# A change to a kernel

A Trainium2 kernel in Tile for eight cores. Each change is traced through the code before it is run; then its result is given, and at the end why.

## The inputs

From the reference program:

~~~python
D_MODEL = 1024
BATCH = 1
SEQ = 2048
DEPTH = 1
D_MIX = D_MODEL
D_HYENA = D_MIX // 2
D_POOL = D_MIX - D_HYENA
HYENA_ORDER = 2
SHORT_CONV = 3
FILTER_EMB = 33
FILTER_HIDDEN = 64
FILTER_INNER = 2
DECAY_TARGET = 1e-2
FAST_DECAY_PCT = 0.3
SLOW_DECAY_PCT = 1.5
POOL_WINDOWS = (2, 4, 8, 16)
N_POOL_GROUPS = len(POOL_WINDOWS)
POOL_GROUP = D_POOL // N_POOL_GROUPS
D_HY_STREAMS = (HYENA_ORDER + 1) * D_HYENA
D_IN_PROJ = D_HY_STREAMS + D_HYENA + 2 * D_POOL
DEEPNORM_ALPHA = (2.0 * DEPTH) ** 0.25
DEEPNORM_BETA = (8.0 * DEPTH) ** -0.25
LN_EPS = 1e-5
kernel_name = "hybrid_hyena_pool_adaln_deepnorm_encoder"
_drawn_inputs = setup_float32
def setup_float32(seed: int = 0) -> dict:
    key = jax.random.key(0)
    ks = jax.random.split(key, 21)
    f32 = jnp.float32
    def nrm(k, shape, scale):
        return jax.random.normal(k, shape, f32) * scale
    n = DEPTH
    return {
        "x": nrm(ks[0], (BATCH, SEQ, D_MODEL), 1.0),
        "c": nrm(ks[1], (BATCH, D_MODEL), 1.0),
        "w_ada": nrm(ks[2], (n, D_MODEL, 3 * D_MODEL), 0.5 * D_MODEL ** -0.5),
        "b_ada": nrm(ks[3], (n, 3 * D_MODEL), 0.02),
        "w_in": nrm(ks[4], (n, D_MODEL, D_IN_PROJ), D_MODEL ** -0.5),
        "b_in": nrm(ks[5], (n, D_IN_PROJ), 0.02),
        "conv_w": nrm(ks[6], (n, SHORT_CONV, D_HY_STREAMS), SHORT_CONV ** -0.5),
        "conv_b": nrm(ks[7], (n, D_HY_STREAMS), 0.02),
        "filt_w1": nrm(ks[8], (n, FILTER_EMB, FILTER_HIDDEN), FILTER_EMB ** -0.5),
        "filt_b1": nrm(ks[9], (n, FILTER_HIDDEN), 0.1),
        "filt_w_inner": nrm(ks[10], (n, FILTER_INNER, FILTER_HIDDEN, FILTER_HIDDEN), FILTER_HIDDEN ** -0.5),
        "filt_b_inner": nrm(ks[11], (n, FILTER_INNER, FILTER_HIDDEN), 0.1),
        "filt_w_out": nrm(ks[12], (n, FILTER_HIDDEN, HYENA_ORDER * 2 * D_HYENA),
                          FILTER_HIDDEN ** -0.5 * (SEQ / 8.0) ** -0.5),
        "filt_freq": 1.0 + nrm(ks[13], (n, FILTER_HIDDEN), 0.1),
        "hyena_bias": nrm(ks[14], (n, HYENA_ORDER, D_HYENA), 1.0),
        "pool_w": nrm(ks[15], (n, N_POOL_GROUPS, POOL_GROUP, POOL_GROUP), POOL_GROUP ** -0.5),
        "pool_scale": 1.0 + nrm(ks[16], (n, D_POOL), 0.1),
        "w_out": nrm(ks[17], (n, D_MIX, D_MODEL), D_MIX ** -0.5 * DEEPNORM_BETA),
        "b_out": nrm(ks[18], (n, D_MODEL), 0.02),
        "ln_g": 1.0 + nrm(ks[19], (n, D_MODEL), 0.05),
        "ln_b": nrm(ks[20], (n, D_MODEL), 0.02),
    }
def setup_float32(seed=0):
    import zlib
    import numpy as np
    out = dict(_drawn_inputs(seed))
    spreads = {}
    factors = {'b_in': 3.832, 'pool_scale': 8.0, 'b_out': 8.0, 'ln_b': 2.95}
    for name, (base, spread) in spreads.items():
        noise = np.random.default_rng([zlib.crc32(name.encode()), seed]).standard_normal(out[name].shape)
        drawn = base * np.exp(spread * noise) if base else spread * noise
        out[name] = jnp.asarray(drawn.astype(out[name].dtype))
    for name, factor in factors.items():
        out[name] = (out[name] * factor).astype(out[name].dtype)
    return out
def setup_inputs():
    return {k: jnp.asarray(v).astype(jnp.bfloat16) for k, v in setup_float32(0).items()}
~~~

## The kernel

This version passes the check below. Parts that the changes do not touch are left out, as marked.

~~~python
import math
from contextlib import ExitStack
import ml_dtypes
import numpy as np
import concourse.bass as bass
import concourse.tile as tile
from concourse import mybir
from concourse.libnrt import PhysicalAddress, get_dma_mask_from_physical, logical_to_physical_core_id
BF = mybir.dt.bfloat16
F32 = mybir.dt.float32
ACT = mybir.ActivationFunctionType
ALU = mybir.AluOpType
GROUPS = [list(range(8))]
L = 2048
N = 4096
MAGIC = 12582912.0
TWO_PI_DOWN = 6.283185
ALPHA = 2.0 ** 0.25
WINDOWS = (2, 4, 8, 16)
def input_shard_spec():
    cores = ("core_a", "core_b", "hbm")
    return {
        "w_ada": (None, None, cores),
        "b_ada": (None, cores),
        "hyena_bias": (None, None, cores),
        "pool_scale": (None, cores),
        "pool_w": (None, ("core_a", "core_b"), None, "hbm"),
    }
def _bf(a):
    return np.ascontiguousarray(np.asarray(a, dtype=np.float64).astype(np.float32).astype(ml_dtypes.bfloat16))
# ... lines 31 to 81 left out
    ct, st = c_.transpose(2, 0, 1), s_.transpose(2, 0, 1)
# ... lines 83 to 92 left out
        def block(ti, to, width):
            src = np.arange(128 * ti, 128 * ti + 128)[:, None]
            dst = to + np.arange(width)[None, :]
            m = ((src >= lo_[dst]) & (src < hi_[dst])) / (hi_[dst] - lo_[dst]).astype(np.float64)
            return m - (src == dst)
# ... lines 98 to 102 left out
_C = _constants()
def kernel(tc, ins, outs):
# ... lines 105 to 110 left out
    ET = mybir.EngineType
    with ExitStack() as es:
        pool = es.enter_context(tc.sbuf_pool(name="sb", bufs=1))
        pool2 = es.enter_context(tc.sbuf_pool(name="sb2", bufs=2))
        psA = es.enter_context(tc.psum_pool(name="psA", bufs=5))
        psB = es.enter_context(tc.psum_pool(name="psB", bufs=3))
        es.enter_context(tc.manual_schedule(engines={ET.SP, ET.Pool, ET.Activation, ET.PE, ET.DVE}))
        def ps(p=psA, dtype=F32):
            if dtype == BF:
                return p.tile([128, 1024], BF, tag="ps", name="psb")
            return p.tile([128, 512], F32, tag="ps", name="psf")
        def sb(shape, name, dtype=BF, tag=None):
            return pool.tile(shape, dtype, name=name, tag=tag or name)
        PADL = 2
        mats = sb([128, 1024], "mats")
        ID = mats[:, 0:128]
        FA = mats[:, 128:256]
        FU = mats[:, 256:512]
        AI = mats[:, 512:768]
# ... lines 130 to 151 left out
        def xtile(n):
            return xst[:, n, :]
        def load_x(n):
            for h in range(2):
                nc.sync.dma_start(out=xtile(n)[:, 512 * h:512 * h + 512], in_=x[0, 128 * n:128 * n + 128, 512 * h:512 * h + 512])
# ... lines 157 to 207 left out
        drA = nc.dram_tensor("drA", [2, 32, 4096], BF)
        zz = sb([128, 2, 1024], "zz", tag="zz")
        U = pool.tile([128, 8, 1024], BF, tag="bigA", name="U")
        Ug = pool.tile([128, 2, 8, 512], BF, tag="bigB", name="Ug")
        junk = sb([1, 2], "junk")
        uown = sb([128, 2, 8, 64], "uown", tag="yp")
        def xt_mm(n):
            px = ps(psA, BF)
            for k in range(8):
                nc.tensor.transpose(px[:, 128 * k:128 * k + 128], xtile(n)[:, 128 * k:128 * k + 128], ID)
            return px
        def xt_ev(n, px, act=False):
            d = U[:, :, 128 * n:128 * n + 128]
            s_ = px[:].rearrange("p (k t) -> p k t", k=8)
            if act:
                nc.scalar.copy(d, s_)
            else:
                nc.vector.tensor_copy(d, s_)
        def xt(n, act=False):
            xt_ev(n, xt_mm(n), act)
# ... lines 228 to 240 left out
        nc.vector.tensor_add(msend[:], pm[:, 0:3], bada[:])
        pf = ps(psB)
        for h in range(2):
            nc.tensor.matmul(pf[64 * h:64 * h + 64, 0:4], lhsT=frows[:], rhs=ID[0:4, 0:4], start=True, stop=True)
        fs = sb([128, 1], "fs", F32)
        nc.vector.tensor_scalar(out=fs[:], in0=pf[:, 0:1], scalar1=1.0 / (2 * math.pi), scalar2=None, op0=ALU.mult)
        fb = sb([128, 3], "fb", F32)
        nc.vector.tensor_scalar(out=fb[:], in0=pf[:, 1:4], scalar1=fs[:], scalar2=None, op0=ALU.mult)
        hsend = sb([64, 256], "hsend")
        modT = sb([128, 8, 3], "modT", F32)
# ... lines 251 to 258 left out
        def prep_scale(m, ks):
            for k in ks:
                nc.vector.tensor_scalar(out=wsm[:, k, 128 * m:128 * m + 128], in0=wsb[:, k, 128 * m:128 * m + 128],
                                        scalar1=sc1[:, k:k + 1], scalar2=None, op0=ALU.mult)
        def prep_bias(m):
            lo = 64 if m == 2 else 0
            pb = ps(psB)
            for k in range(8):
                nc.tensor.matmul(pb[lo:128, 0:1], lhsT=wsb[:, k, 128 * m + lo:128 * m + 128], rhs=shb[:, k:k + 1], start=(k == 0), stop=(k == 7))
            nc.vector.tensor_add(pbias[m][lo:128, :], pb[lo:128, 0:1], vecs[m][lo:128, 0:1])
            if m < 2:
                nc.vector.scalar_tensor_tensor(out=q1b[m][:], in0=pbias[m][:], scalar=vecs[m][:, 2:3], in1=vecs[m][:, 4:5], op0=ALU.mult, op1=ALU.add)
        def project(m, i, pj, ks):
            for k in ks:
                nc.tensor.matmul(pj[:], lhsT=wsm[:, k, 128 * m:128 * m + 128], rhs=U[:, k, 512 * i:512 * i + 512] if i < 2 else Ug[:, i - 2, :, 64 * k:64 * k + 64], start=(k == 0), stop=(k == 7))
        CUTS = (0, 510, 1022, 1534, 2048)
        def conv_ops(m, np_, p, q1, dst, i):
            v = vecs[m]
            lo, hi = CUTS[i], CUTS[i + 1]
            n = hi - lo
            sl = slice(512 * i, 512 * i + 512)
            ops = []
            if m:
                ops.append(lambda: nc.vector.tensor_scalar(out=q1[0:np_, sl], in0=p[0:np_, PADL + 512 * i:PADL + 512 * i + 512], scalar1=v[0:np_, 2:3],
                                                           scalar2=v[0:np_, 4:5], op0=ALU.mult, op1=ALU.add))
            t_ = {}
            def first():
                t_[0], t_[1] = (pool2.tile([128, 514], BF, name="cq%d" % q) for q in range(2))
                nc.vector.tensor_scalar(out=t_[0][0:np_, 0:n], in0=p[0:np_, PADL + lo - 1:PADL + hi - 1], scalar1=v[0:np_, 1:2], scalar2=None, op0=ALU.mult)
            ops.append(first)
            ops.append(lambda: nc.vector.tensor_scalar(out=t_[1][0:np_, 0:n], in0=p[0:np_, PADL + lo + 1:PADL + hi + 1], scalar1=v[0:np_, 3:4], scalar2=None, op0=ALU.mult))
            ops.append(lambda: nc.vector.tensor_add(t_[0][0:np_, 0:n], q1[0:np_, lo:hi], t_[0][0:np_, 0:n]))
            ops.append(lambda: nc.vector.tensor_add(dst[0:np_, lo:hi], t_[0][0:np_, 0:n], t_[1][0:np_, 0:n]))
            return ops
        def proj_vx(i):
            pj = ps(psB)
            project(0, i, pj, range(8))
            nc.scalar.activation(out=pA[:, PADL + 512 * i:PADL + 512 * i + 512], in_=pj[:], func=ACT.Identity, bias=pbias[0][:])
            if i < 3:
                nc.scalar.activation(out=q1A[:, 512 * i:512 * i + 512], in_=pj[:], func=ACT.Identity, scale=vecs[0][:, 2:3], bias=q1b[0][:])
            else:
                nc.vector.tensor_scalar(out=q1A[:, 512 * i:512 * i + 512], in0=pA[:, PADL + 512 * i:PADL + 512 * i + 512], scalar1=vecs[0][:, 2:3],
                                        scalar2=vecs[0][:, 4:5], op0=ALU.mult, op1=ALU.add)
        def conv_vx(i):
            for f in conv_ops(0, 128, pA, q1A, sA, i):
                f()
            if i:
                eng = nc.sync if i == 3 else nc.gpsimd
                lo, hi = (0, 960) if i == 1 else ((960, 1472) if i == 2 else (1472, 2048))
                for h in range(2):
                    eng.dma_start(
                        out=drA[h, lo // 64:hi // 64, :].rearrange("a (c b) -> c a b", b=64),
                        in_=sA[64 * h:64 * h + 64, lo:hi].rearrange("p (a b) -> p a b", b=64))
        kk = sb([128, 64, 64], "kk", tag="kkkim")
        wfog = wfo[:].rearrange("p o (g c) -> p c o g", c=2)
        def taps_mm(bb):
            pk = ps(psA)
            for b8 in range(8):
                b = 8 * bb + b8
                for c2 in range(2):
                    nc.tensor.matmul(pk[64 * c2:64 * c2 + 64, 64 * b8:64 * b8 + 64], lhsT=hE[:, b, :],
                                     rhs=wfog[:, c2, :, :], start=True, stop=True)
            return pk
        def taps_mul(bb, pk):
            nc.vector.tensor_mul(
                kk[:, :, 8 * bb:8 * bb + 8].rearrange("p (o g) b -> p b o g", o=2),
                pk[:].rearrange("p (b o g) -> p b o g", b=8, o=2),
                dec[:, 8 * bb:8 * bb + 8, :].unsqueeze(2).to_broadcast([128, 8, 2, 32]))
            if bb == 0:
                for c2 in range(2):
                    p0 = 64 * c2
                    nc.vector.tensor_add(
                        kk[p0:p0 + 1, :, 0], kk[p0:p0 + 1, :, 0],
                        hbias[p0:p0 + 1, :, :].rearrange("p o (g c) -> p c (o g)", c=2)[:, c2, :])
        gbc = sb([128, 1024], "gbc")
        def gate_rows(h):
            pgb = ps(psB)
            for i in range(4):
                k = 4 * h + i
                nc.tensor.matmul(pgb[:, 128 * i:128 * i + 128], lhsT=gateb[:, k:k + 1].to_broadcast([128, 128]), rhs=ID, start=True, stop=True)
            nc.scalar.copy(gbc[:, 512 * h:512 * h + 512], pgb[:])
        hprev = [None]
        def mlp_mm(layer):
            pp = ps(psB)
            if layer == 0:
                for h in range(2):
                    nc.tensor.matmul(pp[64 * h:64 * h + 64, 0:128], lhsT=w1[:], rhs=zt[:, 128 * h:128 * h + 128], start=True, stop=True)
            else:
                nc.tensor.matmul(pp[:, 0:128], lhsT=wi[:, layer - 1, :], rhs=hprev[0][:], start=True, stop=True)
            y = pool2.tile([128, 128], F32, name="mlpy")
            nc.scalar.activation(out=y[:], in_=pp[:, 0:128], func=ACT.Identity, scale=fs[:], bias=fb[:, layer:layer + 1])
            return y
        def mlp_sin(layer, y):
            r = pool2.tile([128, 128], F32, name="mlpr")
            nc.vector.tensor_scalar(out=r[:], in0=y[:], scalar1=MAGIC, scalar2=MAGIC, op0=ALU.add, op1=ALU.subtract)
            nc.vector.tensor_sub(r[:], y[:], r[:])
            if layer < 2:
                hprev[0] = pool2.tile([128, 128], BF, name="mlph")
                nc.scalar.activation(out=hprev[0][:], in_=r[:], func=ACT.Sin, scale=TWO_PI_DOWN)
            else:
                for h in range(2):
                    nc.scalar.activation(out=hsend[:].rearrange("p (b a) -> p b a", a=4)[:, :, 2 * h:2 * h + 2],
                                         in_=r[64 * h:64 * h + 64, :].rearrange("p (b a) -> p b a", a=2), func=ACT.Sin, scale=TWO_PI_DOWN)
        y_ = mlp_mm(0)
        px = ps(psA, BF)
        for k in range(8):
            nc.tensor.transpose(px[:, 128 * k:128 * k + 128], xown[:, 128 * k:128 * k + 128], ID)
# ... lines 366 to 372 left out
        x1 = xt_mm(1)
        hv = hrecv[:].rearrange("p r (b i) -> p r b i", i=4)
        bfm = sb([128, 32, 128], "bfm")
        bim = sb([128, 32, 128], "bim")
        xres = sb([128, 2, 1024], "xres")
        lng = sb([128, 1024], "lng")
        lnb = sb([128, 1024], "lnb")
        bob = sb([128, 1024], "bob")
        with tc.collective(replica_groups=GROUPS, shared_outs=[modT[:]], sems=1) as cc:
            cc.remote_dma_broadcast_einops(modT[:], msend[:], remote_sem=cc.sems[0], repeat="R p f -> S p R f")
            cc.wait_inc(cc.sems[0], 16, acquire=[modT[:]])
        nc.vector.tensor_scalar(out=sc1[:], in0=mod[:, 8:16], scalar1=1.0, scalar2=None, op0=ALU.add)
        nc.vector.tensor_copy(shb[:], mod[:, 0:8])
        nc.vector.tensor_copy(gateb[:], mod[:, 16:24])
# ... lines 387 to 409 left out
        xt(3, True)
        pv = ps(psB, BF)
        for m in range(3):
            nc.tensor.transpose(pv[:, 8 * m:8 * m + 6], vrows[:, 2 * m:2 * m + 2, :].rearrange("r s q -> r (s q)"), ID[0:6, 0:6])
        for m in range(3):
            nc.vector.tensor_copy(vecs[m][:], pv[:, 8 * m:8 * m + 6])
        prep_bias(0)
        xt(4)
        xt(5, True)
        proj_vx(0)
        nc.vector.tensor_copy(hE[0:64, :, 0:32].rearrange("p b (r i) -> p r b i", i=4), hv)
        nc.vector.tensor_copy(hE[64:128, ::-1, ::-1][:, :, 0:32].rearrange("p b (r i) -> p r b i", i=4), hv)
        xt(6)
        xt(7)
        pks = [taps_mm(bb) for bb in range(3)]
        proj_vx(1)
        for bb in range(3):
            taps_mul(bb, pks[bb])
        pks += [taps_mm(bb) for bb in (3, 4)]
        gate_rows(0)
        gate_rows(1)
        conv_vx(0)
        conv_vx(1)
        wo = sb([128, 8, 1024], "wo")
        proj_vx(2)
        taps_mul(3, pks[3])
        taps_mul(4, pks[4])
        pks += [taps_mm(bb) for bb in (5, 6, 7)]
        for k in range(8):
            nc.scalar.activation(out=wsm[:, k, 128:256], in_=wsb[:, k, 128:256], func=ACT.Identity, scale=sc1[:, k:k + 1])
        conv_vx(2)
        taps_mul(5, pks[5])
        taps_mul(6, pks[6])
        proj_vx(3)
        prep_bias(1)
        conv_vx(3)
        taps_mul(7, pks[7])
        for h in range(2):
            nc.sync.dma_start(out=zz[:, h, :], in_=drA[h, :, :].rearrange("a (c f) -> (a c) f", c=4))
        nc.sync.dma_start(out=bim[:, 16:32, :], in_=biv[:, 16:32, :])
        nc.sync.dma_start(out=wo[:, 4:8, :], in_=ins["w_out"][0, 512:1024, :].rearrange("(k p) n -> p k n", p=128))
        nc.sync.dma_start(out=wpin[:], in_=wv[:, :, 4, bass.ds((pid // 2) * 128, 128)])
        nc.sync.dma_start(out=pw[:], in_=ins["pool_w"].rearrange("o g c d -> (o g c) d"))
        nc.sync.dma_start(out=wsb[:, :, 320:384], in_=wv[:, :, 5, bass.ds(pid * 64, 64)])
        nc.sync.dma_start(out=wo[:, 0:4, :], in_=ins["w_out"][0, 0:512, :].rearrange("(k p) n -> p k n", p=128))
        nc.sync.dma_start(out=band[:], in_=cst["band"][bass.ds(pid // 2, 1), :, :].rearrange("o p f -> (o p) f"))
        nc.sync.dma_start(out=bob[:], in_=ins["b_out"].to_broadcast([128, 1024]))
        nc.sync.dma_start(out=xres[:], in_=x[0].rearrange("(j s p) d -> s p j d", j=2, s=8)[bass.ds(pid, 1), :, :, :].rearrange("s p j d -> (s p) j d"))
        for t_, nm in ((lng, "ln_g"), (lnb, "ln_b")):
            nc.sync.dma_start(out=t_[:], in_=ins[nm].to_broadcast([128, 1024]))
        gaf = sb([128, 32, 128], "gaf", tag="gafxr")
        kre = sb([128, 2, 32, 64], "kre", tag="hEkre")
        kim = sb([128, 2, 32, 64], "kim", tag="kkkim2")
        late = []
        latex = []
        pend = [0]
        seq = [0, 0]
        def post(n):
            while n > 0 and late:
                late.pop(0)()
                seq[1] += 1
                n -= 1
        def need(tok):
            while seq[1] < tok:
                post(1)
        def postx(n):
            while n > 0 and latex:
                tok, f = latex.pop(0)
                need(tok)
                f()
                n -= 1
        def psw(dtype=F32):
            while pend[0] >= 2:
                post(1)
            pend[0] += 1
            return ps(psB, dtype)
        def add(f):
            late.append(f)
            seq[0] += 1
            return seq[0]
        def evac(*fns):
            for f in fns[:-1]:
                add(f)
            def last():
                fns[-1]()
                pend[0] -= 1
            return add(last)
        tok = {}
        def cp(eng, d, s_):
            if eng == 0:
                return lambda: nc.vector.tensor_copy(d, s_)
            return lambda: nc.scalar.copy(d, s_)
        def spectrum_a(o):
            for q in range(4 * o, 4 * o + 4):
                pg = psw()
                for i in range(8):
                    og = 8 * q + i
                    for ri in range(2):
                        nc.tensor.matmul(pg[64 * ri:64 * ri + 64, 64 * i:64 * i + 64], lhsT=kk[:, og, :],
                                         rhs=FA[:, 64 * ri:64 * ri + 64], start=True, stop=True)
                tok["gaf%d" % o] = evac(cp(q % 2, gaf[:, :, 16 * q:16 * q + 16].rearrange("p k c -> p c k"), pg[:].rearrange("p (c k) -> p c k", k=32)))
                yield 0.45
        def spectrum_b(o):
            need(tok["gaf%d" % o])
            for q in range(4):
                pr = psw()
                for i in range(8):
                    k1 = 8 * q + i
                    nc.tensor.matmul(pr[:, 64 * i:64 * i + 64], lhsT=bfm[:, k1, :], rhs=gaf[:, k1, 64 * o:64 * o + 64], start=True, stop=True)
                kq = slice(8 * q, 8 * q + 8)
                prv = pr[:].rearrange("p (k c) -> p k c", c=64)
                evac(cp(q % 2, kre[0:64, o, kq, :], prv[0:64]), cp(q % 2, kim[64:128, o, kq, :], prv[64:128]))
                if q % 2:
                    k2q = slice(8 * q - 8, 8 * q + 8)
                    add(lambda k2q=k2q: nc.vector.tensor_copy(kre[64:128, o, k2q, :], kre[0:64, o, k2q, :]))
                    tok["spec%d" % o] = add(lambda k2q=k2q: nc.vector.tensor_scalar(out=kim[0:64, o, k2q, :], in0=kim[64:128, o, k2q, :], scalar1=-1.0, scalar2=None, op0=ALU.mult))
                yield 0.45
        def drain(g):
            for _ in g:
                post(1)
        sg = sb([64, 2048], "sg", tag="qA")
        G2T = sb([128, 16, 64], "G2T")
        wpT = sb([128, 8, 128], "wpT")
        pg2 = sb([128, 2052], "pg2", tag="pA")
        pgT = sb([128, 16, 128], "pgT", tag="sA")
        yp = sb([128, 16, 64], "yp", tag="yp")
        xr = sb([128, 2, 1024], "xr", F32, tag="gafxr")
        gob = sb([128, 1024], "gob", F32)
        def work_x2():
            for i in range(4):
                pj = psw()
                project(1, i, pj, range(4))
                yield 1.05
                project(1, i, pj, range(4, 8))
                sl = slice(512 * i, 512 * i + 512)
                t_ = evac(lambda sl=sl, i=i, pj=pj: nc.scalar.activation(out=pB[:, PADL + 512 * i:PADL + 512 * i + 512], in_=pj[0:64, :], func=ACT.Identity, bias=pbias[1][0:64, :]),
                     lambda sl=sl, i=i, pj=pj: nc.scalar.activation(out=sg[:, sl], in_=pj[64:128, :], func=ACT.Silu, bias=pbias[1][64:128, :]))
                lo, hi = CUTS[i], CUTS[i + 1]
                for f_ in conv_ops(1, 64, pB, q1B, sB, i) + [lambda lo=lo, hi=hi: nc.gpsimd.tensor_mul(sB[:, lo:hi], sB[:, lo:hi], sg[:, lo:hi])]:
                    latex.append((t_, f_))
                yield 1.05
        def scale_wo(ks):
            for k in ks:
                nc.gpsimd.tensor_mul(wo[:, k, :], wo[:, k, :], gbc[:])
        def work_g2():
            postx(len(latex))
            pgt = psw(BF)
            for i in range(16):
                nc.tensor.transpose(pgt[:, 64 * i:64 * i + 64], sB[:, 128 * i:128 * i + 128], ID[0:64, 0:64])
            tok["g2"] = evac(cp(1, G2T[:].rearrange("p i c -> p (i c)"), pgt[:]))
            yield 1.0
        def work_pool_w1():
            ppt = psw(BF)
            for k in range(8):
                nc.tensor.transpose(ppt[:, 128 * k:128 * k + 128], wpin[:, k, :], ID)
            tok["wpT"] = evac(cp(1, wpT[:].rearrange("p k d -> p (k d)"), ppt[:]))
            yield 0.6
        def work_pool_w2():
            need(tok["wpT"])
            prep_bias(2)
            pwe = psw()
            for k in range(8):
                nc.tensor.matmul(pwe[:, 64 * k:64 * k + 64], lhsT=wpT[:, k, :], rhs=pw[:], start=True, stop=True)
            s8 = sc1[:].unsqueeze(2).to_broadcast([128, 8, 64])
            evac(lambda: nc.vector.tensor_mul(wsm[:, :, 256:320], pwe[:].rearrange("p (k c) -> p k c", c=64), s8))
            tok["pw"] = add(lambda: nc.vector.tensor_mul(wsm[:, :, 320:384], wsb[:, :, 320:384], s8))
            yield 1.0
        def work_pool():
            need(tok["pw"])
            for i in range(4):
                pj = psw()
                project(2, i, pj, range(4))
                yield 1.05
                project(2, i, pj, range(4, 8))
                sl = slice(512 * i, 512 * i + 512)
                tok["pg2"] = evac(lambda sl=sl, pj=pj: nc.scalar.activation(out=pg2[0:64, sl], in_=pj[0:64, :], func=ACT.Identity, scale=vecs[2][0:64, 5:6]),
                     lambda sl=sl, pj=pj: nc.scalar.activation(out=pg2[64:128, sl], in_=pj[64:128, :], func=ACT.Silu, bias=pbias[2][64:128, :]))
                yield 1.05
        def work_pool_t():
            need(tok["pg2"])
            for h in range(2):
                ptt = psw(BF)
                for i in range(8):
                    nc.tensor.transpose(ptt[:, 128 * i:128 * i + 128], pg2[:, 128 * (8 * h + i):128 * (8 * h + i) + 128], ID)
                tok["pgT"] = evac(cp(0, pgT[:, 8 * h:8 * h + 8, :].rearrange("p i c -> p (i c)"), ptt[:]))
                yield 0.6
        def work_band():
            need(tok["pgT"])
            for h in range(2):
                pq = psw()
                a0, a1 = 8 * h, 8 * h + 8
                m0, m1 = max(a0, 1), min(a1, 15)
                B_ = [band[:, 128 * b:128 * b + 128] for b in range(5)]
                def mm(lo, hi, b, off, start, stop):
                    nc.tensor.matmul(pq[:, 64 * (lo - a0):64 * (hi - a0)], lhsT=B_[b], rhs=pgT[:, lo + off:hi + off, 0:64],
                                     start=start, stop=stop, skip_group_check=True)
                if h:
                    mm(a0, a1, 3, -1, True, False)
                    mm(15, 16, 2, 0, False, False)
                    mm(a0, m1, 4, 1, False, False)
                else:
                    mm(a0, a1, 4, 1, True, False)
                    mm(0, 1, 0, 0, False, False)
                    mm(m0, a1, 3, -1, False, False)
                mm(m0, m1, 1, 0, False, True)
                tok["yp"] = evac(lambda h=h, pq=pq: nc.vector.tensor_mul(yp[:, 8 * h:8 * h + 8, :], pq[:].rearrange("p (i c) -> p i c", c=64), pgT[:, 8 * h:8 * h + 8, 64:128]))
                yield 0.9
        def exchange(src, name):
            recv = sb([128, 2, 8, 64], name, tag="z1" if name == "yhr" else name)
            with tc.collective(replica_groups=GROUPS, shared_outs=[recv[:]], sems=1) as cc:
                cc.remote_dma_broadcast_einops(recv[:], src[:].rearrange("p (j s) c -> p j s c", j=2), remote_sem=cc.sems[0],
                                               rearrange="R p j S c -> S p j R c")
                cc.wait_inc(cc.sems[0], 16, acquire=[recv[:]])
            return recv
        def to_lhs(recv, name, p):
            yT = sb([128, 2, 4, 128], name)
            pt_ = ps(p, BF)
            for j in range(2):
                for k in range(4):
                    nc.tensor.transpose(pt_[:, 512 * j + 128 * k:512 * j + 128 * k + 128], recv[:, j, 2 * k:2 * k + 2, :].rearrange("p r c -> p (r c)"), ID)
                if j:
                    nc.vector.tensor_copy(yT[:, j, :, :], pt_[:, 512 * j:512 * j + 512])
                else:
                    nc.scalar.copy(yT[:, j, :, :], pt_[:, 512 * j:512 * j + 512])
            return yT
        def work_yp():
            need(tok["yp"])
            tok["ypr"] = exchange(yp, "ypr")
            scale_wo((1, 0))
            return
            yield
        work = []
        def fill(us):
            while us > 0 and work:
                try:
                    us -= next(work[0])
                except StopIteration:
                    work.pop(0)
        def call(f, *a):
            f(*a)
            return
            yield
        def long_conv(o, zin):
            ga = pool.tile([128, 32, 64], BF, name="ga", tag="zga")
            def stage_a(q):
                pa = ps()
                for i in range(4):
                    g = 4 * q + i
                    for ri in range(2):
                        nc.tensor.matmul(pa[64 * ri:64 * ri + 64, 128 * i:128 * i + 128], lhsT=zin[:, 64 * g:64 * g + 64],
                                         rhs=FU[:, 128 * ri:128 * ri + 128], start=True, stop=True)
                return pa
            def evac_a(q, pa):
                d = ga[:].rearrange("p k (c g) -> p g c k", c=4)[:, 4 * q:4 * q + 4, :, :]
                s_ = pa[:].rearrange("p (g c k) -> p g c k", c=4, k=32)
                if q % 2:
                    nc.vector.tensor_copy(d, s_)
                else:
                    nc.scalar.copy(d, s_)
# ... lines 669 to 671 left out
            postx(2)
            fill(1.1)
            Q = pool.tile([128, 64, 32], BF, name="Q")
            def stage_u(q):
                pu = ps()
                for i in range(8):
                    k1 = 8 * q + i
                    nc.tensor.matmul(pu[:, 64 * i:64 * i + 64], lhsT=bfm[:, k1, :], rhs=ga[:, k1, :], start=True, stop=True)
                us = pool2.tile([128, 512], BF, name="us")
                nc.scalar.copy(us[0:64, :], pu[64:128, :])
                nc.scalar.copy(us[64:128, :], pu[0:64, :])
                return pu, us
            def mult(q, u):
                p12 = pool2.tile([128, 1024], BF, name="p12", tag="mlph")
                nc.vector.tensor_mul(p12[:, 0:512], u[0][:], kre[:, o, 8 * q:8 * q + 8, :].rearrange("p k c -> p (k c)"))
                nc.vector.tensor_mul(p12[:, 512:1024], u[1][:], kim[:, o, 8 * q:8 * q + 8, :].rearrange("p k c -> p (k c)"))
                return p12
            def stage_q(q, p12):
                pq = ps()
                for i in range(8):
                    k1 = 8 * q + i
                    sl = slice(64 * i, 64 * i + 64)
                    nc.tensor.matmul(pq[:, sl], lhsT=bim[:, k1, :], rhs=p12[:, sl], start=True, stop=False)
                    nc.tensor.matmul(pq[:, sl], lhsT=bim[:, k1, :], rhs=p12[:, 512 + 64 * i:512 + 64 * i + 64], start=False, stop=True)
                return pq
            def evac_q(q, pq):
                d = Q[:, :, 8 * q:8 * q + 8].rearrange("p (g c) k -> p k c g", c=4)
                s_ = pq[:].rearrange("p (k c g) -> p k c g", c=4, g=16)
                if q % 2:
                    nc.vector.tensor_copy(d, s_)
                else:
                    nc.scalar.copy(d, s_)
            need(tok["spec%d" % o])
            u0 = stage_u(0)
            m0 = mult(0, u0)
            u1 = stage_u(1)
            post(2)
            fill(1.2)
            m1 = mult(1, u1)
            postx(2)
            pq0 = stage_q(0, m0)
            u2 = stage_u(2)
            evac_q(0, pq0)
            post(2)
            fill(1.0)
            m2 = mult(2, u2)
            postx(2)
            pq1 = stage_q(1, m1)
            u3 = stage_u(3)
            evac_q(1, pq1)
            post(2)
            fill(1.0)
            m3 = mult(3, u3)
            postx(2)
            pq2 = stage_q(2, m2)
            evac_q(2, pq2)
            post(2)
            fill(1.0)
            pq3 = stage_q(3, m3)
            evac_q(3, pq3)
            postx(3)
            fill(1.0)
            post(2)
            Qf = Q[:].rearrange("p c k -> p (c k)")
            R = pool.tile([128, 16, 2, 64], BF, name="R", tag="dR")
            for h in range(2):
                pr_ = ps(psA, BF)
                for i in range(8):
                    g = 8 * h + i
                    nc.tensor.transpose(pr_[:, 128 * i:128 * i + 128], Qf[:, 128 * g:128 * g + 128], ID)
                d = R[:, 8 * h:8 * h + 8, :, :].rearrange("p g r b -> p (g r b)")
                if h:
                    nc.scalar.copy(d, pr_[:])
                else:
                    nc.vector.tensor_copy(d, pr_[:])
            post(2)
            postx(2)
            fill(1.3)
            return R
        work += [work_x2(), work_pool_w1(), spectrum_a(1), work_pool_w2(), spectrum_b(1), work_pool(), work_pool_t(), work_band(), work_yp(), work_g2()]
        fill(3.0)
        post(2)
        drain(spectrum_a(0))
        fill(1.0)
        drain(spectrum_b(0))
        need(tok["spec0"])
        scale_wo((7, 6, 5, 4))
        nc.gpsimd.tensor_mul(gob[:], gbc[:], bob[:])
        scale_wo((3, 2))
        R = long_conv(0, zz[:, 0, :])
        z1 = sb([128, 1024], "z1")
        for h in range(2):
            py = ps()
            for ri in range(2):
                nc.tensor.matmul(py[:], lhsT=AI[:, 128 * ri:128 * ri + 128], rhs=R[:, 8 * h:8 * h + 8, ri, :],
                                 start=(ri == 0), stop=(ri == 1))
            nc.vector.tensor_mul(z1[:, 512 * h:512 * h + 512], py[:], zz[:, 1, 512 * h:512 * h + 512])
        post(2)
        postx(2)
        fill(1.2)
        print("LEFT1", len(work), len(late), len(latex))
        R = long_conv(1, z1)
        print("LEFT2", len(work), len(late), len(latex))
        fill(100.0)
        post(len(late))
        postx(len(latex))
        nc.scalar.activation(out=warm[:], in_=eps[:], func=ACT.Sqrt)
        y2 = sb([128, 16, 64], "y2", tag="wpT")
        for h in range(2):
            py = ps()
            for i in range(8):
                g = 8 * h + i
                for ri in range(2):
                    for par in range(2):
                        nc.tensor.matmul(py[64 * par:64 * par + 64, 64 * i:64 * i + 64], lhsT=R[:, g, ri, :],
                                         rhs=AI2[:, 128 * ri + 64 * par:128 * ri + 64 * par + 64],
                                         start=(ri == 0), stop=(ri == 1), skip_group_check=True)
            dv = y2[:].rearrange("p a (c g) -> p a g c", c=4)[:, :, 8 * h:8 * h + 8, :]
            gv = G2T[:].rearrange("p a (c g) -> p a g c", c=4)[:, :, 8 * h:8 * h + 8, :]
            nc.vector.tensor_mul(dv, py[:].rearrange("p (g c a) -> p a g c", g=8, c=4), gv)
        po = [[ps(psA if j else psB) for n in range(2)] for j in range(2)]
        def out_proj(j, n, yT, k0, first):
            for k in range(4):
                nc.tensor.matmul(po[j][n][:], lhsT=yT[:, j, k, :], rhs=wo[:, k0 + k, 512 * n:512 * n + 512],
                                 start=(first and k == 0), stop=(not first and k == 3), skip_group_check=True)
        yhr = exchange(y2, "yhr")
        ypT = to_lhs(tok["ypr"], "ypT", psA)
        for j in range(2):
            for n in range(2):
                out_proj(j, n, ypT, 4, True)
        for j in range(2):
            nc.vector.scalar_tensor_tensor(out=xr[:, j, :], in0=xres[:, j, :], scalar=ALPHA, in1=gob[:], op0=ALU.mult, op1=ALU.add)
        yhT = to_lhs(yhr, "yhT", psA)
        res = sb([128, 2, 1024], "res", tag="zz")
        CHUNKS = ((0, 0, 256), (0, 256, 512), (0, 512, 1024), (1, 0, 512), (1, 512, 1024))
        allr = [pool.tile([128, 8, 1024], BF, tag="big" + t_, name="allr" + t_) for t_ in "AB"]
        for j in range(2):
            for n in range(2):
                out_proj(j, n, yhT, 0, False)
        for j in range(2):
            s1 = sb([128, 2], f"s1{j}", F32)
            s2 = sb([128, 2], f"s2{j}", F32)
            for n in range(2):
                hv = xr[:, j, 512 * n:512 * n + 512]
                nc.vector.scalar_tensor_tensor(out=hv, in0=po[j][n][:], scalar=1.0, in1=hv, op0=ALU.mult, op1=ALU.add, accum_out=s1[:, n:n + 1])
                sq = pool2.tile([128, 512], BF, name="sq", tag="us")
                nc.scalar.activation(out=sq[:], in_=hv, func=ACT.Square, scale=1.0 / 32, accum_out=s2[:, n:n + 1])
            mu = sb([128, 1], f"mu{j}", F32)
            nc.vector.tensor_scalar(out=mu[:], in0=s1[:, 0:1], scalar1=s1[:, 1:2], scalar2=1.0 / 1024, op0=ALU.add, op1=ALU.mult)
            mu2 = sb([128, 1], f"mu2{j}", F32)
            nc.vector.tensor_mul(mu2[:], mu[:], mu[:])
            var = sb([128, 1], f"var{j}", F32)
            nc.vector.tensor_scalar(out=var[:], in0=s2[:, 0:1], scalar1=s2[:, 1:2], scalar2=mu2[:], op0=ALU.add, op1=ALU.subtract)
            rs = sb([128, 1], f"rs{j}", F32)
            nc.scalar.activation(out=rs[:], in_=var[:], func=ACT.Sqrt, bias=eps[:])
            nc.vector.reciprocal(rs[:], rs[:])
            nm = sb([128, 1], f"nm{j}", F32)
            nc.vector.scalar_tensor_tensor(out=nm[:], in0=mu[:], scalar=-1.0, in1=rs[:], op0=ALU.mult, op1=ALU.mult)
            for jj, c0, c1 in CHUNKS:
                if jj != j:
                    continue
                sl = slice(c0, c1)
                nrm = pool2.tile([128, 512], BF, name="nrm")
                nv = nrm[:, 0:c1 - c0]
                nc.scalar.activation(out=nv, in_=xr[:, j, sl], func=ACT.Identity, scale=rs[:], bias=nm[:])
                nc.vector.tensor_mul(nv, nv, lng[:, sl])
                nc.vector.tensor_add(res[:, j, sl], nv, lnb[:, sl])
        with tc.collective(replica_groups=GROUPS, shared_outs=[allr[0][:], allr[1][:]], sems=len(CHUNKS)) as cc:
            for arm in tc.SwitchCoreId([ET.Pool], n=256):
                base = arm.logical - arm.logical % 8
                dst = logical_to_physical_core_id(base, arm.node_id_4, trn_type="TRN2")
                pa = PhysicalAddress.from_phys(dst, node_id=arm.node_id_4)
                mask = get_dma_mask_from_physical(arm.pa.phys, dst)
                rk = arm.logical % 8
                for ci, (j, c0, c1) in enumerate(CHUNKS):
                    cc.remote_dma(allr[j][:, rk, c0:c1], res[:, j, c0:c1], remote_sem=cc.sems[ci], pid=pa.pnc, routing_id=pa.rid, dma_engine_mask=mask)
                if rk == 0:
                    n_inc = sum(bin(get_dma_mask_from_physical(
                        logical_to_physical_core_id(base + r, arm.node_id_4, trn_type="TRN2"), dst)).count("1") for r in range(8))
                    for ci, (j, c0, c1) in enumerate(CHUNKS):
                        cc.wait_inc(cc.sems[ci], n_inc, acquire=[allr[j][:, :, c0:c1]])
        ov = out[0].rearrange("(j r p) d -> j p r d", j=2, r=8)
        with tc.If(pid == 0):
            for j, c0, c1 in CHUNKS:
                nc.sync.dma_start(out=ov[j, :, :, c0:c1], in_=allr[j][:, :, c0:c1])
~~~

## The check

Each version is built for the chip and then run in the instruction-level simulator with its race detector on. The run must end, and the outputs must be finite and agree with the reference within bounds. A version can fail by a data race, a semaphore race, a deadlock, NaN or inf, wrong values, a read of memory that it has not written, or a refusal by the build. The simulator fills memory that was never written with NaN and refuses most reads of bytes that still belong to an earlier tile. Tile gives a tile its slot at its first write; tiles of one tag take their slots in the order in which the code first writes them, while other ready work may be reordered; a deadlock over slots is found when the kernel is built.

## Change 1, to the kernel above

~~~diff
--- before.py
+++ after.py
@@ -332,7 +332,7 @@
                         hbias[p0:p0 + 1, :, :].rearrange("p o (g c) -> p c (o g)", c=2)[:, c2, :])
         gbc = sb([128, 1024], "gbc")
         def gate_rows(h):
-            pgb = ps(psB)
+            pgb = ps(psA)
             for i in range(4):
                 k = 4 * h + i
                 nc.tensor.matmul(pgb[:, 128 * i:128 * i + 128], lhsT=gateb[:, k:k + 1].to_broadcast([128, 128]), rhs=ID, start=True, stop=True)
@@ -426,8 +426,6 @@
         for bb in range(3):
             taps_mul(bb, pks[bb])
         pks += [taps_mm(bb) for bb in (3, 4)]
-        gate_rows(0)
-        gate_rows(1)
         conv_vx(0)
         conv_vx(1)
         wo = sb([128, 8, 1024], "wo")
@@ -442,6 +440,8 @@
         taps_mul(6, pks[6])
         proj_vx(3)
         prep_bias(1)
+        gate_rows(0)
+        gate_rows(1)
         conv_vx(3)
         taps_mul(7, pks[7])
         for h in range(2):
@@ -639,16 +639,14 @@
             return
             yield
         work = []
+        credit = [0.0]
         def fill(us):
-            while us > 0 and work:
-                try:
-                    us -= next(work[0])
-                except StopIteration:
-                    work.pop(0)
-        def call(f, *a):
-            f(*a)
-            return
-            yield
+            credit[0] += us
+            while credit[0] > 0.2 and work:
+                credit[0] -= next(work.pop(0), 0.0)
+        def weave(*items):
+            for g_, n in items:
+                work.extend([g_] * n)
         def long_conv(o, zin):
             ga = pool.tile([128, 32, 64], BF, name="ga", tag="zga")
             def stage_a(q):
@@ -701,36 +699,38 @@
                     nc.vector.tensor_copy(d, s_)
                 else:
                     nc.scalar.copy(d, s_)
+            while "spec%d" % o not in tok:
+                fill(0.3)
             need(tok["spec%d" % o])
             u0 = stage_u(0)
             m0 = mult(0, u0)
             u1 = stage_u(1)
             post(2)
-            fill(1.2)
+            fill(1.4)
             m1 = mult(1, u1)
             postx(2)
             pq0 = stage_q(0, m0)
             u2 = stage_u(2)
             evac_q(0, pq0)
             post(2)
-            fill(1.0)
+            fill(1.3)
             m2 = mult(2, u2)
             postx(2)
             pq1 = stage_q(1, m1)
             u3 = stage_u(3)
             evac_q(1, pq1)
             post(2)
-            fill(1.0)
+            fill(1.3)
             m3 = mult(3, u3)
             postx(2)
             pq2 = stage_q(2, m2)
             evac_q(2, pq2)
             post(2)
-            fill(1.0)
+            fill(1.3)
             pq3 = stage_q(3, m3)
             evac_q(3, pq3)
             postx(3)
-            fill(1.0)
+            fill(1.3)
             post(2)
             Qf = Q[:].rearrange("p c k -> p (c k)")
             R = pool.tile([128, 16, 2, 64], BF, name="R", tag="dR")
@@ -748,7 +748,10 @@
             postx(2)
             fill(1.3)
             return R
-        work += [work_x2(), work_pool_w1(), spectrum_a(1), work_pool_w2(), spectrum_b(1), work_pool(), work_pool_t(), work_band(), work_yp(), work_g2()]
+        gx, sa, sb_, gp = work_x2(), spectrum_a(1), spectrum_b(1), work_pool()
+        weave((gx, 4), (sa, 1), (gx, 1), (sa, 1), (gx, 1), (work_pool_w1(), 2), (sa, 1), (gx, 1), (sa, 1), (gx, 1),
+              (work_pool_w2(), 2), (gp, 1), (sb_, 1), (gp, 1), (sb_, 1), (gp, 1), (sb_, 1), (gp, 1), (sb_, 1), (gp, 4),
+              (gp, 1), (gx, 1), (sa, 1), (sb_, 1), (work_pool_t(), 3), (work_band(), 3), (work_yp(), 1), (work_g2(), 2))
         fill(3.0)
         post(2)
         drain(spectrum_a(0))
@@ -769,10 +772,10 @@
         post(2)
         postx(2)
         fill(1.2)
-        print("LEFT1", len(work), len(late), len(latex))
+        print("LEFT1", len(work), len(late), len(latex), credit)
         R = long_conv(1, z1)
-        print("LEFT2", len(work), len(late), len(latex))
-        fill(100.0)
+        print("LEFT2", len(work), len(late), len(latex), credit)
+        fill(200.0)
         post(len(late))
         postx(len(latex))
         nc.scalar.activation(out=warm[:], in_=eps[:], func=ACT.Sqrt)
@@ -808,34 +811,51 @@
         for j in range(2):
             for n in range(2):
                 out_proj(j, n, yhT, 0, False)
-        for j in range(2):
-            s1 = sb([128, 2], f"s1{j}", F32)
-            s2 = sb([128, 2], f"s2{j}", F32)
-            for n in range(2):
-                hv = xr[:, j, 512 * n:512 * n + 512]
-                nc.vector.scalar_tensor_tensor(out=hv, in0=po[j][n][:], scalar=1.0, in1=hv, op0=ALU.mult, op1=ALU.add, accum_out=s1[:, n:n + 1])
-                sq = pool2.tile([128, 512], BF, name="sq", tag="us")
-                nc.scalar.activation(out=sq[:], in_=hv, func=ACT.Square, scale=1.0 / 32, accum_out=s2[:, n:n + 1])
-            mu = sb([128, 1], f"mu{j}", F32)
+        st = [[sb([128, n_], f"st{j}{i}", F32) for i, n_ in enumerate((2, 2, 1, 1, 1, 1, 1))] for j in range(2)]
+        def ln_add(j, n):
+            hv = xr[:, j, 512 * n:512 * n + 512]
+            nc.vector.scalar_tensor_tensor(out=hv, in0=po[j][n][:], scalar=1.0, in1=hv, op0=ALU.mult, op1=ALU.add, accum_out=st[j][0][:, n:n + 1])
+        def ln_sq(j, n):
+            sq = pool2.tile([128, 512], BF, name="sq", tag="us")
+            nc.scalar.activation(out=sq[:], in_=xr[:, j, 512 * n:512 * n + 512], func=ACT.Square, scale=1.0 / 32, accum_out=st[j][1][:, n:n + 1])
+        def ln_mu(j):
+            s1, s2, mu, mu2, var, rs, nm = st[j]
             nc.vector.tensor_scalar(out=mu[:], in0=s1[:, 0:1], scalar1=s1[:, 1:2], scalar2=1.0 / 1024, op0=ALU.add, op1=ALU.mult)
-            mu2 = sb([128, 1], f"mu2{j}", F32)
             nc.vector.tensor_mul(mu2[:], mu[:], mu[:])
-            var = sb([128, 1], f"var{j}", F32)
+        def ln_var(j):
+            s1, s2, mu, mu2, var, rs, nm = st[j]
             nc.vector.tensor_scalar(out=var[:], in0=s2[:, 0:1], scalar1=s2[:, 1:2], scalar2=mu2[:], op0=ALU.add, op1=ALU.subtract)
-            rs = sb([128, 1], f"rs{j}", F32)
             nc.scalar.activation(out=rs[:], in_=var[:], func=ACT.Sqrt, bias=eps[:])
             nc.vector.reciprocal(rs[:], rs[:])
-            nm = sb([128, 1], f"nm{j}", F32)
             nc.vector.scalar_tensor_tensor(out=nm[:], in0=mu[:], scalar=-1.0, in1=rs[:], op0=ALU.mult, op1=ALU.mult)
-            for jj, c0, c1 in CHUNKS:
-                if jj != j:
-                    continue
-                sl = slice(c0, c1)
-                nrm = pool2.tile([128, 512], BF, name="nrm")
-                nv = nrm[:, 0:c1 - c0]
-                nc.scalar.activation(out=nv, in_=xr[:, j, sl], func=ACT.Identity, scale=rs[:], bias=nm[:])
-                nc.vector.tensor_mul(nv, nv, lng[:, sl])
-                nc.vector.tensor_add(res[:, j, sl], nv, lnb[:, sl])
+        def ln_act(j, c0, c1):
+            nrm = pool2.tile([128, 512], BF, name="nrm")
+            nc.scalar.activation(out=nrm[:, 0:c1 - c0], in_=xr[:, j, c0:c1], func=ACT.Identity, scale=st[j][5][:], bias=st[j][6][:])
+            return nrm
+        def ln_out(j, c0, c1, nrm):
+            nv = nrm[:, 0:c1 - c0]
+            nc.vector.tensor_mul(nv, nv, lng[:, c0:c1])
+            nc.vector.tensor_add(res[:, j, c0:c1], nv, lnb[:, c0:c1])
+        ln_add(0, 0)
+        ln_sq(0, 0)
+        ln_add(0, 1)
+        ln_sq(0, 1)
+        ln_mu(0)
+        ln_add(1, 0)
+        ln_var(0)
+        n0 = ln_act(0, 0, 256)
+        n1 = ln_act(0, 256, 512)
+        ln_add(1, 1)
+        ln_out(0, 0, 256, n0)
+        ln_out(0, 256, 512, n1)
+        n2 = ln_act(0, 512, 1024)
+        ln_sq(1, 0)
+        ln_sq(1, 1)
+        ln_mu(1)
+        ln_out(0, 512, 1024, n2)
+        ln_var(1)
+        for c0 in (0, 512):
+            ln_out(1, c0, c0 + 512, ln_act(1, c0, c0 + 512))
         with tc.collective(replica_groups=GROUPS, shared_outs=[allr[0][:], allr[1][:]], sems=len(CHUNKS)) as cc:
             for arm in tc.SwitchCoreId([ET.Pool], n=256):
                 base = arm.logical - arm.logical % 8
~~~

### Trace

1. The hunks in order.
   - `gate_rows` takes `pgb` from `psA` (tag `ps`, 5 bufs) instead of `psB` (3 bufs).
   - The two `gate_rows` calls move from before `conv_vx(0)` to after `prep_bias(1)`; they write `gbc`.
   - `fill` is now driven by a running `credit`. Each `work` entry is popped and advanced once by `next(work.pop(0), 0.0)`. `weave` lists a generator several times. `call` goes.
   - `long_conv` gains `while "spec%d" % o not in tok: fill(0.3)`, and its fill amounts rise to 1.4 and 1.3.
   - `work` becomes an interleaved list over `psB`, `kre`, `kim`, `gaf`, `pg2` and others.
   - The prints change, and `fill(100.0)` becomes `fill(200.0)`.
   - The layer norm is split into `ln_*` functions with `st` tiles (names `st00`..`st16`, a few bytes each), `nrm` and `sq`.

2. `gate_rows`. At the new place `taps_mul` 0 to 6 have been traced, so of the taps tiles only `pks[7]` is open in `psA`. Two `pgb` tiles make 3 of 5. `gateb` is written by `nc.vector.tensor_copy(gateb[:], mod[:, 16:24])` far above. The readers of `gbc` (`scale_wo`, `gob`) come later, in the fill phase. PE writes PSUM and ScalarE copies to SBUF, which is legal. Closed.

3. Does each generator get enough turns? `gx` yields 8 times and is listed 4+1+1+1+1+1 = 9. `sa` yields 4 and is listed 5. `sb_` yields 4 and is listed 5. `gp` yields 8 and is listed 4+4+1 = 9. The w1 and w2 items have 2, pool_t 3, band 3, yp 1, g2 2. All run to their end. `need(tok["wpT"])` in w2 follows w1, and `need(tok["gaf1"])` at the first `sb_` turn follows four `sa` turns. No KeyError arises there.

4. Can `psw` spin for ever? Its loop `while pend[0] >= 2: post(1)` needs a closing function in `late`. A half-done `gx` or `gp` holds one `pend` with nothing in `late`. `gx` is finished before `gp` starts, so at most one such holder exists; with `pend` at 2 the other's evacuation is in `late`. The loop ends. At most two `psw` tiles are open, plus one `pb` in `prep_bias(2)`, which makes three of three, and slots come from a free pool. No cycle shows.

5. Is `kre[:, 1]` complete when `long_conv(1)` reads it? The guard asks only whether the key `spec1` exists. The key is set under `if q % 2:`, so first at `q = 1`, when only k rows 0 to 15 are queued. Rows 16 to 31 of `kre[64:128]` and `kim[0:64]` are queued at `q = 3` by `k2q = slice(8 * q - 8, 8 * q + 8)`. So the number of `sb_` turns traced by then must be counted.

6. Cumulative cost of the list.
   - Four `gx` 4.20; `sa` 4.65; `gx` 5.70; `sa` 6.15; `gx` 7.20; w1 7.80 (its second turn costs 0); `sa` 8.25; `gx` 9.30; `sa` 9.75; `gx` 10.80; w2 11.80.
   - `gp` 12.85; `sb_` q0 13.30; `gp` 14.35; `sb_` q1 14.80; `gp` 15.85; `sb_` q2 16.30; `gp` 17.35; `sb_` q3 17.80; `gp` 18.85.
   - An item runs while supply minus spent exceeds 0.2.

7. Supply. `fill(3.0)` and `fill(1.0)` give 4.0. In `long_conv(0)`: 1.1 gives 5.1, 1.4 gives 6.5, four of 1.3 give 11.7, the last 1.3 gives 13.0. The guard there adds nothing, since `spec0` was set by `drain(spectrum_b(0))`. After `z1`, `fill(1.2)` gives 14.2. In `long_conv(1)`, `fill(1.1)` gives 15.3. A few lines of `long_conv` before `postx(2)` are left out; no fill is assumed in them.

8. At supply 15.3, items start while spent is below 15.1. `sb_` q1 starts at 14.35 and leaves 14.80, then `gp` starts at 14.80 and leaves 15.85; stop. Now `spec1` is in `tok`, with q1's token. The guard adds no credit, and `need(tok["spec1"])` posts only rows 0 to 15. `mult(0, u0)` reads rows 0 to 7, which is sound.

9. `fill(1.4)` brings supply to 16.7, limit 16.5: `sb_` q2 starts at 15.85 and leaves 16.30, then `gp` leaves 17.35. `mult(1, u1)` reads rows 8 to 15, also sound.

10. `fill(1.3)` brings 18.0, limit 17.8: `sb_` q3 starts at 17.35 and leaves 17.80. The following `gp` sits on the float boundary and may or may not start; with it the total is 18.85 and the fill stops. The next line is `m2 = mult(2, u2)`.

11. Are the q3 additions posted between their queueing and `mult(2)`? `post(2)` stands before this fill and `postx(2)` after `mult(2)`. Before q3's `psw`, the open tiles are at most q2's `pr` and the second `gp` tile; `psw` posts until one is left. Then `late` holds the remaining `gp` evacuation at most, followed by q3's two evacuations, the `kre[64:128, 1, 16:32]` copy and the `kim[0:64, 1, 16:32]` scale. If the boundary `gp` runs, its `psw` stops as soon as `pend` falls below 2, which the older `gp` evacuation achieves at the latest. If that one was already posted, at most q3's own evacuation could bring `pend` lower, and `pend` would not be at 2 to require it. The two trailing additions stay unposted.

12. So `mult(2)` issues `nc.vector.tensor_mul(p12[:, 0:512], u[0][:], kre[:, o, 8 * q:8 * q + 8, :]...)` with o = 1, q = 2 over all 128 partitions, while partitions 64 to 127 of rows 16 to 23 have no write traced before it. Tile builds dependencies from code order, so the later copy is ordered after the read, not before it.

13. What do those bytes hold? `kre` has tag `hEkre` in a `bufs=1` pool, after `hE`, so they belong to the earlier tile. `kim` has tag `kkkim2` and its half is likewise unwritten under that name. Could an omitted fill save it? Rows 16 to 31 must be queued and posted before `mult(2)`, so roughly one more unit of credit or several more posts would be needed. The guard itself suggests credit is short at this point.

14. Layer norm. `st[j][5]` and `st[j][6]` are `rs` and `nm`, written in `ln_var(j)` before each `ln_act`. `n0` and `n1` fill both `nrm` slots, and their `ln_out` calls precede `n2`. Each `ln_sq(j, n)` follows `ln_add(j, n)`, and `ln_mu(1)` follows both adds. `res` is complete before the collective. The order is sound.

15. Weighing. The gate move, the generator counts, the `psB` count and the layer norm hold. The guard accepts a half-built spectrum, and by the credit arithmetic `mult(2)` of the second convolution reads half of `kre[:, 1, 16:24]` before any write of it, on every schedule. The forecast is a refused read of bytes still owned by `hE`. The remaining doubt is the few unseen lines of `long_conv`.

Verdict before the run: it reads memory that it has not written, or goes out of bounds (chance of passing: 10 in 100).

### Result

The version read memory that it had not written, or went out of bounds.

~~~text
concourse.bass_interp.WorkerFailure: Worker process crashed during simulation: 1 (exit code 1), 2 (exit code 1), 3 (exit code 1), 4 (exit code 1), 5 (exit code 1), 6 (exit code 1), 7 (exit code 1), 8 (exit code 1)
Worker 1 raised RuntimeError: Attempt to read data for sbuf tensor kre_694 (id: 84) accessed memory that's potentially conflicting with
- hE_127 (line 123, id: 25)
(The other workers' errors are in this exception's `raised`, and on stderr.)
~~~

## Why change 1 failed

Another version passed the same check. Against the failing version:

~~~diff
--- before.py
+++ after.py
@@ -522,7 +522,7 @@
                 if q % 2:
                     k2q = slice(8 * q - 8, 8 * q + 8)
                     add(lambda k2q=k2q: nc.vector.tensor_copy(kre[64:128, o, k2q, :], kre[0:64, o, k2q, :]))
-                    tok["spec%d" % o] = add(lambda k2q=k2q: nc.vector.tensor_scalar(out=kim[0:64, o, k2q, :], in0=kim[64:128, o, k2q, :], scalar1=-1.0, scalar2=None, op0=ALU.mult))
+                    tok["spec%d%d" % (o, q)] = add(lambda k2q=k2q: nc.vector.tensor_scalar(out=kim[0:64, o, k2q, :], in0=kim[64:128, o, k2q, :], scalar1=-1.0, scalar2=None, op0=ALU.mult))
                 yield 0.45
         def drain(g):
             for _ in g:
@@ -699,9 +699,9 @@
                     nc.vector.tensor_copy(d, s_)
                 else:
                     nc.scalar.copy(d, s_)
-            while "spec%d" % o not in tok:
+            while "spec%d3" % o not in tok:
                 fill(0.3)
-            need(tok["spec%d" % o])
+            need(tok["spec%d3" % o])
             u0 = stage_u(0)
             m0 = mult(0, u0)
             u1 = stage_u(1)
@@ -757,7 +757,7 @@
         drain(spectrum_a(0))
         fill(1.0)
         drain(spectrum_b(0))
-        need(tok["spec0"])
+        need(tok["spec03"])
         scale_wo((7, 6, 5, 4))
         nc.gpsimd.tensor_mul(gob[:], gbc[:], bob[:])
         scale_wo((3, 2))
~~~

`spectrum_b` writes `kre[64:128, o, k2q, :]` only under `if q % 2:`, so its token `tok["spec%d" % o]` first exists at `q = 1`, when rows 0 to 15 are queued. Rows 16 to 31 are queued at `q = 3`.

The guard `while "spec%d" % o not in tok` accepts that first token. On the printed fills, 15.3 of credit has been supplied when `long_conv(1)` reaches it; two `sb_` turns have then been traced. The third turn comes in the next fill, the fourth in the fill just before `mult(2, u2)`, and its copy is still unposted in `late`. `mult(2)` then reads `kre[:, 1, 16:24]` on all partitions, half of it never written under that name. Those bytes (tag `hEkre`) still belong to `hE`, as the message says. That `mult(2)` is the reader is likely; the message names only the tiles.

The rule comes from the code: a token covers only the work queued up to it. In the passing kernel the serial list and fills of at least 13.9 brought all four turns before `need`; 13.15 is spent when the last starts.

The repair's per-`q` token and `spec%d3` guard cure this: all 32 rows are posted first. A chip would multiply old bytes, giving wrong values (not run).

The trace in hindsight. The forecast was right, by the right cause. Steps 5 to 12 decided it: the key set at `q = 1`, the credit 15.3 at the guard, turns three and four in the fills before `mult(1)` and `mult(2)`. Recounted: 10.80, 14.80, 17.80 and supplies 15.3, 16.7, 18.0 all hold. One side remark is false: step 13's "roughly one more unit of credit". On the printed fills and posts, one unit more at the guard still leaves the copy queued at `q = 3` unposted at `mult(2)`; more than 2.25 is needed for the guard to find the fourth turn traced. It did not touch the forecast. Step 13's "suggests credit is short" is a guess; the supply in steps 7 and 8 rests on no fill in the left-out lines of `long_conv`. The result settles the doubt that those lines might have saved the read, and that the bytes were `hE`'s. The gate move, pool counts and layer norm stand in the passing version too.

To carry over. When serial work is interleaved in a change and a guard tests only that a key exists, check which turn first sets the key, and whether the work behind it covers every row the consumer reads.
